# A change to a kernel

A Trainium2 kernel in Tile. Each change is traced through the code before it is run; then its result is given, and at the end why.

## The inputs

From the reference program:

~~~python
D_MODEL = 1024
BATCH = 1
SEQ = 256
DEPTH = 1
DEC_BATCH = 1
DEC_SEQ = 512
PAST_LEN = 128
RW = D_MODEL // 2
RN = 64
RH = RW // RN
DECAY_LORA = 64
AAA_LORA = 64
GATE_LORA = 160
GN_EPS = 64e-5
GW = D_MODEL - RW
GH = 4
GV = GW // GH
GK = GV // 2
GK_LORA = 16
GATE_NORM = 16.0
CHUNK = 64
GLA_EPS = 1e-5
R_COLS = 3 * RW + 2 * DECAY_LORA + 2 * AAA_LORA + GATE_LORA
G_COLS = 2 * GH * GK + GH * GV + GK_LORA + GH * GV
N_IN = R_COLS + G_COLS
N_MEM = 256
X_HEADS = 4
X_HD = D_MODEL // X_HEADS
D_FF = 4 * D_MODEL
NORM_EPS = 1e-6
kernel_name = 'hymba_rwkv7_gla_sandwich_encoder'
~~~

The reference program's inputs, by name, type and shape:

~~~text
x_prompt: float32 [1, 256, 1024]
x_sample: float32 [1, 512, 1024]
mem_prompt: float32 [1, 256, 1024]
mem_sample: float32 [1, 256, 1024]
g_mix_pre: float32 [1, 1024]
w_in: float32 [1, 1024, 3504]
mu_prev: float32 [1, 1952]
mu_next: float32 [1, 1952]
w0_f: float32 [1, 512]
w2_f: float32 [1, 64, 512]
w0_b: float32 [1, 512]
w2_b: float32 [1, 64, 512]
a0_f: float32 [1, 512]
a2_f: float32 [1, 64, 512]
a0_b: float32 [1, 512]
a2_b: float32 [1, 64, 512]
g2: float32 [1, 160, 512]
k_k: float32 [1, 512]
k_a: float32 [1, 512]
r_k: float32 [1, 8, 64]
lnx_w: float32 [1, 512]
lnx_b: float32 [1, 512]
gk2_f: float32 [1, 16, 256]
gkb_f: float32 [1, 256]
gk2_b: float32 [1, 16, 256]
gkb_b: float32 [1, 256]
gla_norm_w: float32 [1, 128]
w_out: float32 [1, 1024, 1024]
g_mix_post: float32 [1, 1024]
g_x_pre: float32 [1, 1024]
g_mem: float32 [1, 1024]
wq_x: float32 [1, 1024, 1024]
wkv_x: float32 [1, 1024, 2048]
wo_x: float32 [1, 1024, 1024]
g_x_post: float32 [1, 1024]
g_ffn_pre: float32 [1, 1024]
w_ff1: float32 [1, 1024, 4096]
w_ff2: float32 [1, 4096, 1024]
g_ffn_post: float32 [1, 1024]
~~~

## The kernel

This version passes the check below. Parts that the changes do not touch are left out, as marked.

~~~python
from contextlib import ExitStack
import concourse.bass as bass
import concourse.tile as tile
from concourse import mybir
from concourse.masks import make_identity
from concourse._compat import with_exitstack
F32 = mybir.dt.float32
F32R = mybir.dt.float32r
AF = mybir.ActivationFunctionType
ALU = mybir.AluOpType
PSUM = bass.MemoryType.PSUM
DRAM = bass.MemoryType.DRAM
PE = mybir.EngineType.PE
P = 128
D = 1024
KD = 8
T = 768
SEQS = ((0, 512), (512, 256))
NCH = 12
# ... lines 20 to 22 left out
WBUFS = 4
# ... lines 24 to 27 left out
def kernel_body(ctx: ExitStack, tc: tile.TileContext, I, y_prompt, y_sample):
# ... lines 29 to 33 left out
    def dma(out, in_):
        return nc.sync.dma_start(out=out, in_=in_)
# ... lines 36 to 41 left out
                reason="psum group order",
            )
        return ins
    x_in = (I["x_sample"][0], I["x_prompt"][0])
    y_out = (y_sample[0], y_prompt[0])
    def x_rows(i):
        return x_in[0][i * P:(i + 1) * P, :] if i < 4 else x_in[1][(i - 4) * P:(i - 3) * P, :]
    def y_rows(i):
        return y_out[0][i * P:(i + 1) * P, :] if i < 4 else y_out[1][(i - 4) * P:(i - 3) * P, :]
# ... lines 51 to 57 stand in the diff
        return ps.tile([P, 512], F32, tag="d", bufs=2, name=name)
    def psm(name):
        return ps.tile([P, 512], F32, tag="m", bufs=2, name=name)
    def psc(name):
        return ps.tile([P, 512], F32, tag="c", bufs=3, name=name)
    def psn(name):
        return ps.tile([P, 512], F32, tag="n", bufs=1, name=name)
    turn = [0]
    def pst(name):
        turn[0] += 1
        return (psc, psn)[turn[0] % 2](name)
    psy = psc
    hT_hi = hp.tile([P, KD, T], F32R, tag="hh", name="hT_hi")
    hT_lo = hp.tile([P, KD, T], F32R, tag="hl", name="hT_lo")
    rk_cm = tc.tile_pool(name="rk", bufs=1, reuse_waits="tile")
    rk = rk_cm.__enter__()
    lp_cm = tc.tile_pool(name="lp", bufs=1, reuse_waits="tile")
    lp = lp_cm.__enter__()
    ident = cp.tile([P, P], F32, name="ident")
    make_identity(nc, ident)
# ... lines 78 to 89 left out
    def tri_mask(name, cmps):
        m = cp.tile([P, 2, 64], F32, name=name)
        pool.memset(m, 1.0)
        for d, step in enumerate((1, -1)):
# ... lines 94 to 97 left out
    def bc(ap, n):
        return ap.unsqueeze(1).broadcast_to([ap.shape[0], n, ap.shape[1]])
    def fl(ap):
        return ap.rearrange("p a b -> p (a b)")
    def bl(ap, n):
        return ap.unsqueeze(2).broadcast_to([ap.shape[0], ap.shape[1], n])
    HS = (slice(0, 64), slice(64, 128))
# ... lines 105 to 109 left out
    def split(hi, lo, src, lo_eng=None):
        if lo_eng is pool:
            pool.tensor_copy(out=hi, in_=src)
        else:
            act.activation(out=hi, in_=src, func=AF.Copy)
        (lo_eng or pool).tensor_tensor(out=lo, in0=src, in1=hi, op=ALU.subtract)
    nraw = [0]
    def load_split(src, hi, lo, lo_eng=None):
        for c0 in range(0, src.shape[-1], 256):
            cs = slice(c0, min(c0 + 256, src.shape[-1]))
            with tc.high_priority():
                raw = wp.tile([P, 256], F32, tag=("wr", "wh", "wl")[nraw[0] % 3], bufs=WBUFS, name="raw")[:, 0:cs.stop - c0]
                nraw[0] += 1
                dma(raw, src[:, cs])
                split(hi[:, cs], lo[:, cs], raw, lo_eng)
    def load_split2(src, hi, lo, lo_eng=None):
        for c0 in range(0, src.shape[-1], 512):
            cs = slice(c0, min(c0 + 512, src.shape[-1]))
            with tc.high_priority():
                raw = lo[:, cs].bitcast(F32)
                dma(raw, src[:, cs])
                split(hi[:, cs], lo[:, cs], raw, lo_eng)
    def rstd_of(sp, src, eps, n, tag, junk=None):
        if junk is None:
            junk = sp.tile([P, n], F32, tag=tag + "j", bufs=1, name="junk")
        ss = sp.tile([P, 1], F32, tag=tag + "s", bufs=4, name="ss")
        act.activation(out=junk, in_=src, func=AF.Square, accum_out=ss)
        ms = sp.tile([P, 1], F32, tag=tag + "m", bufs=4, name="ms")
        pool.tensor_scalar(out=ms, in0=ss, scalar1=1.0 / n, scalar2=eps, op0=ALU.mult, op1=ALU.add)
        rs = sp.tile([P, 1], F32, tag=tag + "r", bufs=4, name="rs")
        pool.tensor_tensor(out=rs, in0=ms, in1=neg_half, op=ALU.pow)
        return rs
    def gain_row(sp, name, tag="grow"):
        g = sp.tile([P, D], F32, tag=tag, bufs=1, name="grow")
        dma(g, I[name].broadcast_to([P, D]))
        return g
    def pre_norm(sp, xt, tag, g, xn=None, junk=None):
        rs = rstd_of(sp, xt, 1e-6, D, tag, junk)
        if xn is None:
            xn = sp.tile([P, D], F32, tag=tag + "xn", bufs=2, name="xn")
        dve.scalar_tensor_tensor(out=xn, in0=xt, scalar=rs, in1=g, op0=ALU.mult, op1=ALU.mult)
        return xn
    def half_to_channels(xn, half, i, hi, lo, psf=psm):
        ts_ = slice(i * P, (i + 1) * P)
        k0 = half * 4
        pt = psf("ptr")
        blocks = [x[:, k:k + P] for x in xn for k in range(0, x.shape[-1], P)]
        for k, b in enumerate(blocks):
            pe.transpose(out=pt[:, k * P:(k + 1) * P], in_=b, identity=ident)
        pt = pt.rearrange("p (k x) -> p k x", k=4)
        act.activation(out=hi[:, k0:k0 + 4, ts_], in_=pt, func=AF.Copy)
        dve.tensor_tensor(out=lo[:, k0:k0 + 4, ts_], in0=pt, in1=hi[:, k0:k0 + 4, ts_], op=ALU.subtract)
    def to_channels(xn, i, hi, lo):
        for half in range(2):
            half_to_channels([xn[:, half * 512:half * 512 + 512]], half, i, hi, lo)
    def load_block(parts, m, kd=KD, tag="w", kg=2, bufs=WBUFS, raw_bufs=WBUFS, pool_=None):
        sp = pool_ or wp
        res = []
        for k0 in range(0, kd, kg):
            with tc.high_priority():
                raw = sp.tile([P, kg, m], F32, tag=tag + "r", bufs=raw_bufs, name="wraw")
                for src, c0 in parts:
                    dma(raw[:, :, c0:c0 + src.shape[-1]], src[k0 * P:(k0 + kg) * P, :].rearrange("(k p) c -> p k c", p=P))
                hi = sp.tile([P, kg, m], F32R, tag=tag + "h", bufs=bufs, name="whi")
                lo = sp.tile([P, kg, m], F32R, tag=tag + "l", bufs=bufs, name="wlo")
                split(hi, lo, raw)
                res += [(hi[:, k, :], lo[:, k, :]) for k in range(kg)]
        return res
    def load_into(parts, m, hi, lo):
        his, los = ([t[:, k, :] for t in ts for k in range(t.shape[1])] for ts in (hi, lo))
        n = hi[0].shape[1]
        for k0 in range(0, KD, 2):
            raw = wp.tile([P, 2, m], F32, tag=("wr", "wh", "wl")[nraw[0] % 3], bufs=WBUFS, name="wraw")
# ... lines 183 to 188 left out
    def mm3(out, pairs):
        n = 3 * len(pairs)
        i = 0
        for (ah, al), (bh, bl) in pairs:
            for a, b in ((ah, bh), (ah, bl), (al, bh)):
                pe.matmul(out=out, lhsT=a, rhs=b, start=(i == 0), stop=(i == n - 1))
                i += 1
    def channels_product(w, m, hi, lo, seqs=SEQS, wc0=0):
        res = []
        for c0, n in seqs:
            pd = psd("pd")
            mm3(pd[0:m, 0:n], [((wh[:, wc0:wc0 + m], wl[:, wc0:wc0 + m]),
                                (hi[:, k, c0:c0 + n], lo[:, k, c0:c0 + n])) for k, (wh, wl) in enumerate(w)])
            res.append((c0, n, pd))
        return res
# ... lines 204 to 214 left out
        xts[i] = lp.tile([P, D], F32, tag="lo", bufs=6, name=f"xt{i}")
# ... lines 216 to 218 left out
    def small_load(i):
# ... lines 220 to 229 left out
        small_w.append((w, m, lp.tile([m, T], F32, name=f"small{i}")))
# ... lines 231 to 233 left out
    rows = lp.tile([P, P], F32, name="rows")
# ... lines 235 to 247 left out
    def shift_evac(res, mu, dst, m=P):
        for c0, n, pd in res:
# ... lines 250 to 257 left out
    with tc.high_priority(offset=9000):
# ... lines 259 to 276 left out
    g_mix = lp.tile([P, D], F32, tag="grow", name="g_mix")
# ... lines 278 to 285 left out
    def small_part(i, part):
        w, m, st = small_w[i]
        c0 = (512, 0, 256)[part]
        pd = small_ps[i][:, c0:c0 + 256] if part else psn("pd")[:, 0:256]
# ... lines 290 to 326 left out
    gz = dp.tile([4, P, T], F32, name="gz")
# ... lines 328 to 344 left out
    def to_places(dst, src, d):
        src = src.rearrange("p (q c) x -> p q (c x)", c=2) if len(src.shape) == 3 else             src.rearrange("p (q c) h x -> p q (c h x)", c=2)
# ... lines 347 to 353 left out
    def rk_(tag, shape=None):
        return rk.tile(shape or [P, T], F32, tag=tag, name=tag)
    def rkv_block(p, i, dst):
        c0, mu = ((512, 4), (0, 0), (1024, 8))[i]
# ... lines 358 to 378 left out
        c0 = (1952, 2208, 2992, 2464)[g] + i * P
        w = load_block([(w_cols(c0, P), 0)], P)
        ot = hp.tile([P, T], F32, tag="gd", bufs=2, name="gd")
        for c, n, pd in channels_product(w, P, hT_hi, hT_lo):
# ... lines 383 to 388 left out
    if True:
# ... lines 390 to 403 left out
        def halves(name, t, lo_eng=None):
            hi = lp.tile(list(t.shape), F32R, name=f"{name}_hi")
            lo = lp.tile(list(t.shape), F32R, name=f"{name}_lo")
# ... lines 407 to 421 left out
        with tc.high_priority(offset=3000):
            for p in range(4):
                cs = slice(p * P, (p + 1) * P)
                for kind in (0, 2):
                    ots = [lp.tile([P, T], F32, tag="lo", bufs=6, name="lo_t") for _ in range(2)]
# ... lines 427 to 437 left out
                ots = [lp.tile([P, T], F32, tag="lo", bufs=6, name="lo_t") for _ in range(2)]
# ... lines 439 to 464 left out
    mp_cm = tc.tile_pool(name="mp", bufs=1, reuse_waits="tile")
# ... lines 466 to 471 left out
        tdz.append(mp.tile([P, NCH, 32], F32, name=f"tdz{d}"))
# ... lines 473 to 480 left out
    def pt_(tag, bufs=1):
        return mp.tile([P, T], F32, tag=tag, bufs=bufs, name=tag)
    def v3(ap, lo=0, hi=P):
        return ap[lo:hi, :].rearrange("p (c t) -> p c t", t=64)
    def head_sums(src, fn, psf=psn, seqs=SEQS):
        for c0, n in seqs:
# ... lines 487 to 506 left out
        kd = st["kds"] if d == 0 else wc
# ... lines 508 to 528 left out
        for c0, n in ((0, 8), (8, 4)):
# ... lines 530 to 598 left out
        st = dict(p=p, k=k_)
        with tc.high_priority(offset=2000):
# ... lines 601 to 604 left out
        with tc.high_priority(offset=2000):
            inverses(sts[p])
    def joined(p):
        with tc.high_priority(offset=6000):
# ... lines 609 to 650 left out
    with tc.tile_pool(name="gp", bufs=1, reuse_waits="tile") as gp:
# ... lines 652 to 656 left out
        def gla_head(h):
            qs, ks, z, vn = (slot_(4 * (h % 2) + i) for i in range(4))
# ... lines 659 to 691 left out
            at = ks.rearrange("p (c x t) -> p c x t", x=2, t=64)
# ... lines 693 to 719 left out
            for c0, n in ((0, 4), (8, 2)):
                for par in range(2):
                    pt = psm("gds").rearrange("p (c e) -> p c e", e=P)
                    cs = [c0 + par + 2 * i for i in range(n)]
                    rs = slice(par * 64, par * 64 + 64)
# ... lines 725 to 733 left out
            for c0, n in SEQS:
                po = psy("go")
                prev = None
                for c in range(0, n, P):
                    for j in range(2):
                        cc, tk = (c0 + c) // 64 + j, slice(c0 + c + 64 * j, c0 + c + 64 * j + 64)
# ... lines 740 to 782 left out
    mq1_cm = tc.tile_pool(name="mq1", bufs=1, reuse_waits="tile")
# ... lines 784 to 820 left out
    def step(st, x, j, pc):
        (xv, a_, bkt, rbk, tp), sl, us = at_step(x, j)
        first = x != 1 and j == 0
# ... lines 824 to 827 left out
        for i, u in enumerate(us):
            for h, hs in enumerate(HS):
                rs = HS[1 - h] if first else slice(0, P)
# ... lines 831 to 845 left out
        if nxt:
# ... lines 847 to 849 left out
            t1 = mq1.tile([P, 2, 64], F32, tag="t1", bufs=3, name="t1")
# ... lines 851 to 875 left out
    def finish(st, seqs=SEQS, tiles=None, mixed=None):
# ... lines 877 to 880 left out
        cs = slice(a, b)
        head_sums(pa, lambda c0, n, pt: dve.scalar_tensor_tensor(
            out=pa[:, c0:c0 + n], in0=pt[:, 0:n], scalar=-1.0 / 64, in1=pa[:, c0:c0 + n], op0=ALU.mult, op1=ALU.add), psm, seqs)
        act.activation(out=pb[:, cs], in_=pa[:, cs], func=AF.Square)
        head_sums(pb, lambda c0, n, pt: act.activation(
            out=pb[:, c0:c0 + n], in_=pt[:, 0:n], func=AF.Ln, bias=eps_gn, scale=1.0 / 64), psm, seqs)
        act.activation(out=pb[:, cs], in_=pb[:, cs], func=AF.Exp, scale=-0.5)
        dve.scalar_tensor_tensor(out=pa[:, cs], in0=pa[:, cs], scalar=cvc("lnx_w", p), in1=pb[:, cs], op0=ALU.mult, op1=ALU.mult)
        dma(bon[:, cs], bond[p][:, cs])
        dve.scalar_tensor_tensor(out=pa[:, cs], in0=bon[:, cs], scalar=cvc("lnx_b", p), in1=pa[:, cs], op0=ALU.add, op1=ALU.add)
        dma(gt[:, cs], lora[p, 4][:, cs])
        dve.tensor_tensor(out=pa[:, cs], in0=pa[:, cs], in1=gt[:, cs], op=ALU.mult)
        if mixed:
            split(mixed[0][:, cs], mixed[1][:, cs], pa[:, cs], dve)
        else:
            dma(mixd[p], pa)
    def memory():
        hi, lo = (mq2.tile([P, KD, 512], F32R, name=n) for n in ("mem_hi", "mem_lo"))
        res = [(hi[:, k, :], lo[:, k, :]) for k in range(KD)]
        for k in range(KD):
            load_split(memd[k], *res[k])
        return res
    def memory_block(mem, b):
        w = load_block([(wkv[:, b * P:(b + 1) * P], 0)], P)
        pd, prev = psd("pd"), None
        for k, (wh, wl) in enumerate(w):
            for i, (x, y) in enumerate(((wh, mem[k][0]), (wh, mem[k][1]), (wl, mem[k][0]))):
                for c0 in (0, 256):
                    prev = order_after(pe.matmul(
                        out=pd[:, c0:c0 + 256], lhsT=x, rhs=y[:, c0:c0 + 256],
                        start=(k + i + c0 == 0), stop=(k + i + c0 == KD + 257)), prev)
        if b >= KD:
            ot = mq2.tile([P, 512], F32, tag="mo", bufs=1, name="mo")
            with tc.high_priority():
                act.activation(out=ot, in_=pd, func=AF.Copy)
            pd = psd("kvt")
            for j in range(4):
                pe.transpose(out=pd[:, j * P:(j + 1) * P], in_=ot[:, j * P:(j + 1) * P], identity=ident)
        ot = mq2.tile([P, 512], F32, tag="mo", bufs=1, name="mo")
        with tc.high_priority():
            act.activation(out=ot, in_=pd, func=AF.Copy)
        if b < KD:
            dma(kvk[b], ot)
        else:
            dma(kvv[:, :, (b - KD) * P:(b - KD + 1) * P].rearrange("j p e -> p j e"),
# ... lines 926 to 929 left out
    def prods(p, gs):
        if 0 <= p < 4:
            with tc.high_priority(offset=3000):
                for g in gs:
                    products(sts[p], g)
    def stage(q):
        jobs = []
        if q:
            jobs.append((sts[q - 1], 1))
        if q < 4:
            sts[q]["ya"] = yas[q % 3]
            jobs += [(sts[q], 0), (sts[q], 2)]
        pcs = [psc("rec") for _ in jobs]
        for j in range(4):
            with tc.high_priority(offset=4000):
                for (st, x), pc in zip(jobs, pcs):
# ... lines 946 to 954 left out
    hp_cm.__exit__(None, None, None)
    mq2_cm = tc.tile_pool(name="mq2", bufs=1, reuse_waits="tile")
    mq2 = mq2_cm.__enter__()
# ... lines 958 to 967 left out
    with tc.high_priority(offset=2000):
        finish(sts[0])
    joined(3)
    for q in (2, 3):
        stage(q)
        with tc.high_priority(offset=2000):
# ... lines 974 to 979 left out
    planes += [mp.tile([P, T], F32R, tag=t, bufs=4 if t == "lsb" else n, name="mix_" + t)
               for t, n in (("wa", 1), ("wb", 1), ("wc", 1), ("r", 1), ("kds", 1), ("kk", 2), ("px", 1), ("tt0", 1), ("tt1", 1),
                            ("lsb", 2)) for _ in range(n)]
    mix = {k: (planes[2 * i], planes[2 * i + 1]) for i, k in enumerate(order)}
    mo = [mp.tile([P, T], F32, tag="lsb", bufs=4, name="mo") for _ in range(2)]
    tiles = (mq2.tile([P, T], F32, tag="fb", name="fb"), *mo)
    with tc.high_priority(offset=2000):
        finish(sts[3], SEQS[1:], tiles, mix[3])
    stage(4)
# ... lines 989 to 995 stand in the diff
    planes = []
    for n in ("snf", "sqf"):
        t = mp.tile([P, 2, 512], F32R, tag=n, name="w_" + n)
        planes += [t[:, 0, :], t[:, 1, :]]
    for g in (0, 4, 1, 5):
        t = mq1.tile([P, 5, 512], F32R, tag=f"pl{g}", name=f"w_pl{g}")
        planes += [t[:, i, :] for i in range(5)]
    planes += [mq1.tile([P, 512], F32R, tag="bkg", bufs=3, name="w_bkg") for _ in range(3)]
# ... lines 1004 to 1006 left out
    for i, k in enumerate(order):
        pl = planes[4 * i:4 * i + 4]
        wt[k] = pl[0:2], pl[2:4]
        for half in range(2):
            load_split(I["w_out"][0][k * P:(k + 1) * P, half * 512:half * 512 + 512], wt[k][0][half], wt[k][1][half],
                       lo_eng=dve)
    x1d = dp.tile([T, D], F32, name="x1d")
    x2d = dp.tile([T, D], F32, name="x2d")
    def load_half(sp, w, c0, kd=KD, kg=2, bufs=4):
        return load_block([(w[:, c0:c0 + 512], 0)], 512, kd=kd, tag="W", kg=kg, bufs=bufs, raw_bufs=2, pool_=sp)
    def tokens_product(w, hi, lo, i, kd=KD):
        pd = psd("pd")
        ts_ = slice(i * P, (i + 1) * P)
        mm3(pd, [((hi[:, k, ts_], lo[:, k, ts_]), w[k]) for k in range(kd)])
        return pd
    CS = (slice(0, 512), slice(512, D))
    def rstd(sp, ss):
        ms = sp.tile([P, 1], F32, tag="ms2", bufs=2, name="ms2")
        pool.tensor_scalar(out=ms, in0=ss[:, 0:1], scalar1=ss[:, 1:2], scalar2=1e-6, op0=ALU.add, op1=ALU.add)
# ... lines 1026 to 1038 stand in the diff
        hl = hp.tile([P, KD, T], F32R, tag="hl", name="hT_lo")
        for i in range(6):
            ts_ = slice(i * P, (i + 1) * P)
            res, mo, xn = rows()
            for r_, cs in zip(res, CS):
                dma(r_, res_rows(i)[:, cs])
            ss = sp.tile([P, 2], F32, tag="ss2", bufs=2, name="ss2")
            for half in range(2):
                pd = (psd, psy)[i % 2]("po")
                mm3(pd, [((h[k][0][:, ts_], h[k][1][:, ts_]), (wt[k][0][half], wt[k][1][half])) for k in wt])
                with tc.high_priority():
                    act.activation(out=mo[half], in_=pd, func=AF.Square, scale=1.0 / 32, accum_out=ss[:, half:half + 1])
                    dve.tensor_tensor(out=mo[half], in0=pd, in1=g[:, CS[half]], op=ALU.mult)
            with tc.high_priority():
                rs = rstd(sp, ss)
                ss = sp.tile([P, 2], F32, tag="ss3", bufs=2, name="ss3")
                for half, cs in enumerate(CS):
                    dve.scalar_tensor_tensor(out=res[half], in0=mo[half], scalar=rs, in1=res[half], op0=ALU.mult, op1=ALU.add)
                    dma(xd[ts_, cs], res[half])
                    act.activation(out=mo[half], in_=res[half], func=AF.Square, scale=1.0 / 32, accum_out=ss[:, half:half + 1])
                rs = rstd(sp, ss)
                for half, cs in enumerate(CS):
                    w = 512 // len(xn[half])
                    for j, x in enumerate(xn[half]):
                        qs = slice(j * w, j * w + w)
                        dve.scalar_tensor_tensor(out=x, in0=res[half][:, qs], scalar=rs, in1=gp[:, cs][:, qs],
                                                 op0=ALU.mult, op1=ALU.mult)
                    half_to_channels(xn[half], half, i, hh, hl)
        return hh, hl
    g_post = mp.tile([P, D], F32, tag="sxf", name="g_post")
    dma(g_post, I["g_mix_post"].broadcast_to([P, D]))
    with tc.tile_pool(name="op1", bufs=1, reuse_waits="tile") as op1:
        g_pre = gain_row(op1, "g_x_pre")
        xn = [[op1.tile([P, 512], F32, name="xn")], [t[:, 512:T] for t in mo]]
        mo = [t[:, 0:512] for t in mo]
        def rows():
            return ((rk.tile([P, T], F32, tag="k", name="res0")[:, 0:512], mq1.tile([P, T], F32, tag="ya0", name="res1")[:, 0:512]), mo, xn)
        hT_hi, hT_lo = out_projection(op1, wt, mix, x_rows, rows, g_post, x1d, g_pre)
    mq1_cm.__exit__(None, None, None)
    mp_cm.__exit__(None, None, None)
    rk_cm.__exit__(None, None, None)
    wq = I["wq_x"][0]
    with tc.tile_pool(name="ao", bufs=1, reuse_waits="tile") as ao:
        oh = ao.tile([P, KD, T], F32R, name="oh")
        ol = ao.tile([P, KD, T], F32R, name="ol")
        ap_cm = tc.tile_pool(name="ap", bufs=2, reuse_waits="tile")
        ap = ap_cm.__enter__()
        def queries(h):
            qh = ap.tile([P, 2, T], F32R, tag="qh", name="qh")
            ql = ap.tile([P, 2, T], F32R, tag="ql", name="ql")
            for b in range(2):
                w = load_block([(wq[:, (2 * h + b) * P:(2 * h + b + 1) * P], 0)], P)
                for c0, n, pd in channels_product(w, P, hT_hi, hT_lo):
                    with tc.high_priority():
                        act.activation(out=qh[:, b, c0:c0 + n], in_=pd[:, 0:n], func=AF.Copy)
                        dve.tensor_tensor(out=ql[:, b, c0:c0 + n], in0=pd[:, 0:n], in1=qh[:, b, c0:c0 + n], op=ALU.subtract)
            return qh, ql
        ahead_q = queries(0)
        wo = {}
        for h in range(4):
            (kh, kl), (vh, vl) = [[ap.tile([P] + sh, F32R, tag=t + x, bufs=1, name=t + x) for x in "hl"]
                                  for t, sh in (("k", [2, 512]), ("v", [4, 256]))]
            for i in range(4):
                raw = ap.tile([P, 512], F32, tag="kvr", bufs=2, name="kvr")
                if i < 2:
                    dma(raw, kvk[2 * h + i])
                    split(kh[:, i, :], kl[:, i, :], raw)
                else:
                    raw = raw.rearrange("p (j e) -> p j e", e=256)
                    js = slice(2 * i - 4, 2 * i - 2)
                    dma(raw, kvv[js, :, h * 256:(h + 1) * 256].rearrange("j p e -> p j e"))
                    split(vh[:, js, :], vl[:, js, :], raw)
# ... lines 1111 to 1117 stand in the diff
                for i in range(c0 // P, (c0 + n) // P):
                    tk = slice(i * P, (i + 1) * P)
                    pm = pst("xs")
                    mm3(pm[:, 0:256], [((qh[:, b, tk], ql[:, b, tk]), (kh[:, b, ms], kl[:, b, ms])) for b in range(2)])
                    mx = ap.tile([P, 1], F32, tag="mx", bufs=4, name="mx")
                    dve.tensor_reduce(out=mx, in_=pm[:, 0:256], axis=mybir.AxisListType.X, op=ALU.max)
                    nm = ap.tile([P, 1], F32, tag="nm", bufs=4, name="nm")
                    pool.tensor_scalar(out=nm, in0=mx, scalar1=-X_SCALE, scalar2=None, op0=ALU.mult)
                    pr = ap.tile([P, 256], F32, tag="pr", bufs=6, name="pr")
                    sm = ap.tile([P, 1], F32, tag="sm", bufs=4, name="sm")
                    act.activation(out=pr, in_=pm[:, 0:256], func=AF.Exp, scale=X_SCALE, bias=nm, accum_out=sm)
# ... lines 1129 to 1131 left out
                    pts.append(pr)
                th = ap.tile([P, 2, 512], F32R, tag="th", bufs=1, name="th")
                tl = ap.tile([P, 2, 512], F32R, tag="tl", bufs=1, name="tl")
                for m in range(2):
                    pt = psm("xt")
                    for j, pr in enumerate(pts):
                        pe.transpose(out=pt[:, j * P:(j + 1) * P], in_=pr[:, m * P:(m + 1) * P], identity=ident)
                    act.activation(out=th[:, m, 0:n], in_=pt[:, 0:n], func=AF.Copy)
                    dve.tensor_tensor(out=tl[:, m, 0:n], in0=pt[:, 0:n], in1=th[:, m, 0:n], op=ALU.subtract)
                for e in range(2):
                    es = slice(e * P, (e + 1) * P)
                    pm = psy("xo")
                    mm3(pm[:, 0:n], [((vh[:, 2 * s_ + m, es], vl[:, 2 * s_ + m, es]), (th[:, m, 0:n], tl[:, m, 0:n]))
                                     for m in range(2)])
                    act.activation(out=oh[:, 2 * h + e, c0:c0 + n], in_=pm[:, 0:n], func=AF.Copy)
# ... lines 1147 to 1199 stand in the diff
    'gk2_f', 'gkb_f', 'gk2_b', 'gkb_b', 'gla_norm_w', 'w_out', 'g_mix_post', 'g_x_pre', 'g_mem',
    'wq_x', 'wkv_x', 'wo_x', 'g_x_post', 'g_ffn_pre', 'w_ff1', 'w_ff2', 'g_ffn_post',
]
_OUTS = [(1, 256, 1024), (1, 512, 1024)]
def kernel(**inputs):
    import numpy as np
    import concourse.bacc as bacc
    from concourse.bass_utils import run_bass_kernel_spmd
    nc = bacc.Bacc("TRN2", target_bir_lowering=False, num_devices=1)
    arrays, aps = {}, {}
    for name in _INS:
        a = np.ascontiguousarray(inputs[name])
        arrays[f"in_{name}_dram"] = a
        aps[name] = nc.dram_tensor(f"in_{name}_dram", a.shape, mybir.dt.from_np(a.dtype), kind="ExternalInput").ap()
    outs = [nc.dram_tensor(f"out_{i}_dram", shape, F32, kind="ExternalOutput").ap() for i, shape in enumerate(_OUTS)]
# ... lines 1215 to 1218 left out
~~~

## The check

Each version is built for the chip and then run in the instruction-level simulator with its race detector on. The run must end, and the outputs must be finite and agree with the reference within bounds. A version can fail by a data race, a semaphore race, a deadlock, NaN or inf, wrong values, a read of memory that it has not written, or a refusal by the build. The simulator fills memory that was never written with NaN and refuses most reads of bytes that still belong to an earlier tile. Tile gives a tile its slot at its first write; tiles of one tag take their slots in the order in which the code first writes them, while other ready work may be reordered; a deadlock over slots is found when the kernel is built. The race detector takes semaphore waits and drains, with what follows from them, as order. Queue order serves between TensorE's matmuls and transposes, except in the row-tile case below; on another engine it does not order a compute instruction's write after an earlier compute instruction's read, whatever the distance. It also counts as data races, when nothing orders them, two engines on one PSUM bank and 32-partition quadrant, reads included; two matmuls from different row tiles of one tiling mode into one bank and quadrant; and two Pool instructions in which different Q7 cores both read or both write the same 16 partitions, the cores being counted from each operand's start partition. A wait on an engine's compute instruction covers its earlier compute instructions. Most reads of SBUF or PSUM bytes last written under another tensor's name are refused, padding included.

## Change 1, to the kernel above

~~~diff
--- before.py
+++ after.py
@@ -51,7 +51,8 @@
     cp = ctx.enter_context(tc.tile_pool(name="cp", bufs=1, reuse_waits="tile"))
     hp_cm = tc.tile_pool(name="hp", bufs=1, side="right", reuse_waits="tile")
     hp = hp_cm.__enter__()
-    wp = ctx.enter_context(tc.tile_pool(name="wp", bufs=2, reuse_waits="tile"))
+    wp_cm = tc.tile_pool(name="wp", bufs=2, reuse_waits="tile")
+    wp = wp_cm.__enter__()
     dp = ctx.enter_context(tc.tile_pool(name="dp", bufs=1, space=DRAM))
     ps = ctx.enter_context(tc.tile_pool(name="ps", bufs=1, space=PSUM))
     def psd(name):
@@ -989,7 +990,8 @@
     with tc.high_priority(offset=4000):
         finish(sts[3], SEQS[:1], tiles, mix[3])
     mq2_cm.__exit__(None, None, None)
-    hp = ctx.enter_context(tc.tile_pool(name="hp2", bufs=1, side="right", reuse_waits="tile"))
+    hp_cm = tc.tile_pool(name="hp2", bufs=1, side="right", reuse_waits="tile")
+    hp = hp_cm.__enter__()
     for k in order:
         if k != 3:
             load_split(mixd[k], *mix[k], lo_eng=pool)
@@ -1026,13 +1028,12 @@
         rs = sp.tile([P, 1], F32, tag="rs2", bufs=2, name="rs2")
         pool.tensor_tensor(out=rs, in0=ms, in1=neg_half, op=ALU.pow)
         return rs
-    def load_rows(sp, w, ks):
+    def load_rows(sp, w, half, ks):
         res = {}
         for k in ks:
-            hi = sp.tile([P, D], F32R, name=f"W_hi{k}")
-            lo = sp.tile([P, D], F32R, name=f"W_lo{k}")
-            load_split(w[k * P:(k + 1) * P, :], hi, lo)
-            res[k] = (hi[:, 0:512], hi[:, 512:D]), (lo[:, 0:512], lo[:, 512:D])
+            hi, lo = (sp.tile([P, 512], F32R, name=f"W_{x}{k}{half}") for x in ("hi", "lo"))
+            load_split(w[k * P:(k + 1) * P, CS[half]], hi, lo)
+            res[k] = hi, lo
         return res
     def out_projection(sp, wt, h, res_rows, rows, g, xd, gp):
         hh = hp.tile([P, KD, T], F32R, tag="hh", name="hT_hi")
@@ -1111,7 +1112,7 @@
             qh, ql = ahead_q
             if h < 3:
                 ahead_q = queries(h + 1)
-                wo.update(load_rows(ao, I["wo_x"][0], range(2 * h, min(2 * h + 2, 4))))
+                wo.update(load_rows(ao, I["wo_x"][0], 0, range(3 * h, min(3 * h + 3, KD))))
             for s_, (c0, n) in enumerate(SEQS):
                 ms = slice(s_ * 256, s_ * 256 + 256)
                 pts = []
@@ -1147,53 +1148,285 @@
                     dve.tensor_tensor(out=ol[:, 2 * h + e, c0:c0 + n], in0=pm[:, 0:n], in1=oh[:, 2 * h + e, c0:c0 + n],
                                       op=ALU.subtract)
         ap_cm.__exit__(None, None, None)
+        hp_cm.__exit__(None, None, None)
+        hb_cm = tc.tile_pool(name="hb", bufs=1, side="right", reuse_waits="tile")
+        hb = hb_cm.__enter__()
+        blk = [[[hb.tile([P, 4, 384], F32R, name=f"h{x}{j}{l}") for x in "hl"] for l in range(2)] for j in range(2)]
         with tc.tile_pool(name="op2", bufs=1, reuse_waits="tile") as op2:
-            wo.update(load_rows(op2, I["wo_x"][0], range(4, KD)))
-            g_post, g_pre = gain_row(op2, "g_x_post"), gain_row(op2, "g_ffn_pre", "gpre")
-            def rows():
-                ts = [op2.tile([P, D], F32, tag=t, bufs=2, name=t) for t in ("res", "mo")]
-                res, mo = [(t[:, 0:512], t[:, 512:D]) for t in ts]
-                return res, mo, [[m] for m in mo]
-            hT_hi, hT_lo = out_projection(op2, wo, [(oh[:, k, :], ol[:, k, :]) for k in range(KD)],
-                                          lambda i: x1d[i * P:(i + 1) * P, :], rows, g_post, x2d, g_pre)
-    with tc.tile_pool(name="fp", bufs=1, reuse_waits="tile") as fp:
-        acc = fp.tile([P, 6, D], F32, name="acc")
-        g = gain_row(fp, "g_ffn_post")
-        for f in range(8):
-            uh = fp.tile([P, 4, T], F32R, tag="uh", bufs=2, name="uh")
-            ul = fp.tile([P, 4, T], F32R, tag="ul", bufs=2, name="ul")
-            for b in range(4):
-                w = load_block([(I["w_ff1"][0][:, (4 * f + b) * P:(4 * f + b + 1) * P], 0)], P)
-                for c0, n, pd in channels_product(w, P, hT_hi, hT_lo):
-                    rl = fp.tile([P, 512], F32, tag="rl", bufs=2, name="rl")
-                    act.activation(out=rl[:, 0:n], in_=pd[:, 0:n], func=AF.Relu)
-                    act.activation(out=uh[:, b, c0:c0 + n], in_=rl[:, 0:n], func=AF.Square)
-                    dve.tensor_tensor(out=rl[:, 0:n], in0=rl[:, 0:n], in1=rl[:, 0:n], op=ALU.mult)
-                    pool.tensor_tensor(out=ul[:, b, c0:c0 + n], in0=rl[:, 0:n], in1=uh[:, b, c0:c0 + n], op=ALU.subtract)
-            ws = [load_half(fp, I["w_ff2"][0][f * 512:(f + 1) * 512, :], half * 512, kd=4) for half in range(2)]
-            for half, i in ((h, i) for h in range(2) for i in range(6)) if f < 7 else ((h, i) for i in range(6) for h in range(2)):
-                if f == 7 and not half:
-                    ss = fp.tile([P, 2], F32, tag="ss2", bufs=2, name="ss2")
-                    res = fp.tile([P, D], F32, tag="res", bufs=2, name="res")
+            wo2 = load_rows(op2, I["wo_x"][0], 1, range(KD))
+            def gain_half(name, half, tag):
+                g_ = op2.tile([P, 512], F32, tag=tag, name="ghalf")
+                dma(g_, I[name][:, CS[half]].broadcast_to([P, 512]))
+                return g_
+            g_post = [gain_half("g_x_post", 0, "gA"), gain_half("g_x_post", 1, "gB")]
+            g_pre = [gain_half("g_ffn_pre", 0, "gC")]
+            mo0, sums = [], []
+            for i in range(6):
+                ts_ = slice(i * P, (i + 1) * P)
+                pd = (psd, psy)[i % 2]("po")
+                mm3(pd, [((oh[:, k, ts_], ol[:, k, ts_]), wo[k]) for k in range(KD)])
+                ss = op2.tile([P, 2], F32, tag="ss2", bufs=6, name="ss2")
+                mo = op2.tile([P, 512], F32, tag="mo0", bufs=6, name="mo0")
+                with tc.high_priority():
+                    act.activation(out=mo, in_=pd, func=AF.Square, scale=1.0 / 32, accum_out=ss[:, 0:1])
+                    dve.tensor_tensor(out=mo, in0=pd, in1=g_post[0], op=ALU.mult)
+                mo0.append(mo)
+                sums.append(ss)
+            g_pre.append(gain_half("g_ffn_pre", 1, "gA"))
+            for i in range(6):
+                ts_ = slice(i * P, (i + 1) * P)
+                res = op2.tile([P, D], F32, tag="res", bufs=2, name="res")
+                dma(res, x1d[ts_, :])
+                mo = mo0[i], op2.tile([P, 512], F32, tag="mo1", bufs=2, name="mo1")
+                pd = (psd, psy)[i % 2]("po")
+                mm3(pd, [((oh[:, k, ts_], ol[:, k, ts_]), wo2[k]) for k in range(KD)])
+                ss = sums[i]
+                with tc.high_priority():
+                    act.activation(out=mo[1], in_=pd, func=AF.Square, scale=1.0 / 32, accum_out=ss[:, 1:2])
+                    dve.tensor_tensor(out=mo[1], in0=pd, in1=g_post[1], op=ALU.mult)
+                    rs = rstd(op2, ss)
+                    ss = op2.tile([P, 2], F32, tag="ss3", bufs=2, name="ss3")
+                    for half, cs in enumerate(CS):
+                        dve.scalar_tensor_tensor(out=res[:, cs], in0=mo[half], scalar=rs, in1=res[:, cs], op0=ALU.mult, op1=ALU.add)
+                        dma(x2d[ts_, cs], res[:, cs])
+                        act.activation(out=mo[half], in_=res[:, cs], func=AF.Square, scale=1.0 / 32, accum_out=ss[:, half:half + 1])
+                    rs = rstd(op2, ss)
+                    for half, cs in enumerate(CS):
+                        dve.scalar_tensor_tensor(out=mo[half], in0=res[:, cs], scalar=rs, in1=g_pre[half],
+                                                 op0=ALU.mult, op1=ALU.mult)
+                        pt = psm("ptr")
+                        for k in range(4):
+                            pe.transpose(out=pt[:, k * P:(k + 1) * P], in_=mo[half][:, k * P:(k + 1) * P], identity=ident)
+                        pt = pt.rearrange("p (k x) -> p k x", k=4)
+                        hi, lo = (x[:, :, i % 3 * P:i % 3 * P + P] for x in blk[half][i // 3])
+                        act.activation(out=hi, in_=pt, func=AF.Copy)
+                        dve.tensor_tensor(out=lo, in0=pt, in1=hi, op=ALU.subtract)
+    wp_cm.__exit__(None, None, None)
+    LEFT = ("12", "11", "s1", "s2", "s4", "s3", "22")
+    RIGHT = ("21", "11", "t1", "t2", "22", "t3", "t4")
+    ud = dp.tile([8, 7, P, T], F32, name="ud")
+    with tc.tile_pool(name="f1", bufs=1, reuse_waits="tile") as f1, tc.tile_pool(name="fw", bufs=1, reuse_waits="tile") as fw:
+        def sub(out, a, b):
+            dve.tensor_tensor(out=out, in0=a, in1=b, op=ALU.subtract)
+        def stage_tile(tag, name):
+            return f1.tile([P, 2, 384], F32, tag="u" + tag, name=name)
+        class Weights:
+            count = 0
+            def __init__(self, layer, f):
+                self.layer, self.f, self.t = layer, f, {}
+            def raw(self, ij):
+                t = fw.tile([P, 1024], F32, tag=f"w{ij}{self.f % 2}", name=f"w{ij}")
+                i, j = int(ij[0]) - 1, int(ij[1]) - 1
+                if self.layer == 1:
+                    src = I["w_ff1"][0][j * 512:j * 512 + 512, self.f * 512 + i * 256:self.f * 512 + i * 256 + 256]
+                else:
+                    src = I["w_ff2"][0][self.f * 512 + i * 256:self.f * 512 + i * 256 + 256, j * 512:j * 512 + 512]
+                dma(t.rearrange("p (k c) -> p k c", c=src.shape[1]), src.rearrange("(k p) c -> p k c", p=P))
+                self.t[ij] = t
+            def temp(self, name):
+                self.t[name] = fw.tile([P, 1024], F32, tag="w" + ("s1" if name in ("s1", "t3") else "s2"), name="w" + name)
+                return self.t[name]
+            def get(self, name):
+                t = self.t
+                if self.layer == 1:
+                    if name == "s1":
+                        dve.tensor_tensor(out=self.temp("s1"), in0=t["21"], in1=t["22"], op=ALU.add)
+                    elif name == "s2":
+                        sub(self.temp("s2"), t["s1"], t["11"])
+                    elif name == "s4":
+                        sub(t["12"], t["12"], t["s2"])
+                        t["s4"] = t["12"]
+                    elif name == "s3":
+                        sub(t["21"], t["11"], t["21"])
+                        t["s3"] = t["21"]
+                else:
+                    if name == "t1":
+                        sub(self.temp("t3"), t["22"], t["12"])
+                        sub(t["12"], t["12"], t["11"])
+                        t["t1"] = t["12"]
+                    elif name == "t2":
+                        sub(self.temp("t2"), t["22"], t["t1"])
+                    elif name == "t4":
+                        sub(t["21"], t["21"], t["t2"])
+                        t["t4"] = t["21"]
+                n = Weights.count % 4
+                Weights.count += 1
+                hi, lo = (fw.tile([P, 1024], F32R, tag=f"w{x}{n}", name=f"w{x}") for x in "hl")
+                split(hi, lo, t[name])
+                c = 256 if self.layer == 1 else 512
+                return [x.rearrange("p (k c) -> p k c", c=c) for x in (hi, lo)]
+        def accumulate(out, pairs, first, last):
+            n = 3 * len(pairs)
+            i = 0
+            for (ah, al), (bh, bl) in pairs:
+                for a, b in ((ah, bh), (ah, bl), (al, bh)):
+                    pe.matmul(out=out, lhsT=a, rhs=b, start=first and i == 0, stop=last and i == n - 1,
+                              skip_group_check=True)
+                    i += 1
+        bank = [0]
+        def psz(name):
+            bank[0] += 1
+            return (psd, psm, psd, psm, psn)[bank[0] % 5](name)
+        weights = {}
+        for f in range(2):
+            weights[f] = Weights(1, f)
+        for f, ij in ((0, "12"), (0, "11")):
+            weights[f].raw(ij)
+        jobs = [(0, 0), (0, 1), (1, 0), (1, 1)] + [(f, n) for f in (0, 1) for n in range(2, 7)]
+        jobs += [(f, n) for f in range(2, 8) for n in range(7)]
+        ready = {}
+        def prepare(f, n):
+            w = weights.setdefault(f, Weights(1, f))
+            for ij in {0: ("12", "11"), 1: ("21", "22")}.get(n, ()):
+                if ij not in w.t:
+                    w.raw(ij)
+            ready[f, n] = w.get(LEFT[n])
+        for job in jobs[:3]:
+            prepare(*job)
+        h = {"11": blk[0][0], "21": blk[1][0], "22": blk[1][1], "t1": blk[0][1]}
+        for t in ("t2", "t3", "t4"):
+            h[t] = [f1.tile([P, 4, 384], F32R, tag=t + x, name=t + x) for x in "hl"]
+        fl32 = {}
+        for q in range(2):
+            ks = slice(2 * q, 2 * q + 2)
+            for ij, (j, l) in {"12": (0, 1), "11": (0, 0), "22": (1, 1), "21": (1, 0)}.items():
+                fl32[ij, q] = stage_tile({"12": "a", "11": "b", "22": "c", "21": "d"}[ij] + str(q), "hsum")
+        def both(q, ij, j, l):
+            ks = slice(2 * q, 2 * q + 2)
+            dve.tensor_tensor(out=fl32[ij, q], in0=blk[j][l][0][:, ks, :], in1=blk[j][l][1][:, ks, :], op=ALU.add)
+        def halves_of(t, q, src, lo_eng):
+            ks = slice(2 * q, 2 * q + 2)
+            split(h[t][0][:, ks, :], h[t][1][:, ks, :], src, lo_eng)
+        for q in range(2):
+            both(q, "11", 0, 0)
+        for q in range(2):
+            both(q, "12", 0, 1)
+            sub(fl32["11", q], fl32["12", q], fl32["11", q])
+            halves_of("t1", q, fl32["11", q], dve)
+        for q in range(2):
+            both(q, "22", 1, 1)
+            sub(fl32["12", q], fl32["22", q], fl32["12", q])
+            sub(fl32["22", q], fl32["22", q], fl32["11", q])
+            halves_of("t2", q, fl32["22", q], dve)
+        for q in range(2):
+            halves_of("t3", q, fl32["12", q], dve)
+            both(q, "21", 1, 0)
+            sub(fl32["21", q], fl32["21", q], fl32["22", q])
+            halves_of("t4", q, fl32["21", q], dve)
+        state = {}
+        for at, (f, n) in enumerate(jobs):
+            if at + 3 < len(jobs):
+                prepare(*jobs[at + 3])
+            wh, wl = ready.pop((f, n))
+            bh, bl = h[RIGHT[n]]
+            st = state.setdefault(f, {})
+            for ct in range(2):
+                if n == 1:
+                    st["x", ct] = psc("fx")
+                if n in (0, 2):
+                    st["z", ct] = psz("fz")
+                pd = st["z" if n in (0, 2, 4) else "x", ct][:, 0:384]
+                cs = slice(ct * P, ct * P + P)
+                accumulate(pd, [((wh[:, k, cs], wl[:, k, cs]), (bh[:, k, :], bl[:, k, :])) for k in range(4)],
+                           n < 3, n in (0, 4, 6))
+                with tc.high_priority():
+                    if n in (0, 2, 3):
+                        if ct == 0:
+                            st[n] = stage_tile("k" + "0 12"[n], "keep")
+                        act.activation(out=st[n][:, ct, :], in_=pd, func=AF.Copy)
+                    elif n == 6:
+                        if ct == 0:
+                            st["21"] = stage_tile("d0", "u21")
+                        act.activation(out=st["21"][:, ct, :], in_=pd, func=AF.Relu)
+                    else:
+                        ij, tag, other = {1: ("11", "a0", 0), 4: ("12", "b0", 3), 5: ("22", "c0", 2)}[n]
+                        if ct == 0:
+                            st[ij] = stage_tile(tag, "u" + ij)
+                        dve.tensor_tensor(out=st[ij][:, ct, :], in0=pd, in1=st[other][:, ct, :], op=ALU.add)
+            if n in (1, 4, 5):
+                u = st[{1: "11", 4: "12", 5: "22"}[n]]
+                act.activation(out=u, in_=u, func=AF.Relu)
+                act.activation(out=u, in_=u, func=AF.Square)
+            if n == 1:
+                dma(ud[f, 1], fl(u))
+            elif n == 5:
+                dma(ud[f, 6], fl(u))
+                s1, s2 = stage_tile("a1", "us1"), stage_tile("b1", "us2")
+                pool.tensor_tensor(out=s1, in0=st["12"], in1=u, op=ALU.add)
+                dma(ud[f, 2], fl(s1))
+                sub(s2, s1, st["11"])
+                dma(ud[f, 3], fl(s2))
+                sub(st["12"], st["11"], st["12"])
+                dma(ud[f, 5], fl(st["12"]))
+                st["s2"] = s2
+            elif n == 6:
+                u = st["21"]
+                act.activation(out=u, in_=u, func=AF.Square)
+                dma(ud[f, 0], fl(u))
+                s4 = stage_tile("c1", "us4")
+                sub(s4, u, st["s2"])
+                dma(ud[f, 4], fl(s4))
+        hb_cm.__exit__(None, None, None)
+        with tc.tile_pool(name="us", bufs=1, side="right", reuse_waits="tile") as us:
+            acc = [f1.tile([P, D], F32, tag=t, name="acc") for t in ("t2h", "t2l", "t3h", "t3l", "t4h", "t4l")]
+            g = us.tile([P, D], F32, name="grow")
+            jobs = [(c, n, s_) for c in range(4) for n in range(7) for s_ in (2 * c, 2 * c + 1)]
+            weights = {}
+            def prepare2(c, n, s_):
+                w = weights.setdefault(s_, Weights(2, s_))
+                for ij in {0: ("21", "11"), 1: ("12", "22")}.get(n, ()):
+                    w.raw(ij)
+                u = us.tile([P, T], F32, tag="ur", bufs=3, name="ur")
+                dma(u, ud[s_, n])
+                uh, ul = (us.tile([P, T], F32R, tag="u" + x, bufs=4, name="u" + x) for x in "hl")
+                split(uh, ul, u, lo_eng=None)
+                ready[s_, n] = [x.rearrange("p (k t) -> p k t", k=2) for x in (uh, ul)], w.get(RIGHT[n])
+            TO = ((0, 0, True), (0, 0, False), (3, 1, True), (0, 1, True), (0, 1, False), (3, 1, False), (3, 0, True))
+            sums = {}
+            def final(i, half):
+                o = acc[i][:, CS[half]]
+                if i not in sums:
+                    res = us.tile([P, D], F32, tag="res", bufs=2, name="res")
                     dma(res, x2d[i * P:(i + 1) * P, :])
-                pd = tokens_product(ws[half], uh, ul, i, kd=4)
-                o = acc[:, i, half * 512:half * 512 + 512]
-                if f == 0:
-                    act.activation(out=o, in_=pd, func=AF.Copy)
-                else:
-                    dve.tensor_tensor(out=o, in0=pd, in1=o, op=ALU.add)
-                if f == 7:
-                    with tc.high_priority():
-                        junk = fp.tile([P, 512], F32, tag="junk", bufs=1, name="junk")
-                        act.activation(out=junk, in_=o, func=AF.Square, scale=1.0 / 32, accum_out=ss[:, half:half + 1])
-                        dve.tensor_tensor(out=o, in0=o, in1=g[:, CS[half]], op=ALU.mult)
-                if f == 7 and half:
-                    with tc.high_priority():
-                        rs = rstd(fp, ss)
-                        for cs in CS:
-                            dve.scalar_tensor_tensor(out=res[:, cs], in0=acc[:, i, cs], scalar=rs, in1=res[:, cs],
-                                                     op0=ALU.mult, op1=ALU.add)
-                            dma(y_rows(i)[:, cs], res[:, cs])
+                    sums[i] = us.tile([P, 2], F32, tag="ss2", bufs=6, name="ss2"), res
+                ss, res = sums[i]
+                junk = us.tile([P, 512], F32, tag="junk", name="junk")
+                act.activation(out=junk, in_=o, func=AF.Square, scale=1.0 / 32, accum_out=ss[:, half:half + 1])
+                dve.tensor_tensor(out=o, in0=o, in1=g[:, CS[half]], op=ALU.mult)
+                if half == (1 if i < 3 else 0):
+                    rs = rstd(us, ss)
+                    for cs in CS:
+                        dve.scalar_tensor_tensor(out=res[:, cs], in0=acc[i][:, cs], scalar=rs, in1=res[:, cs],
+                                                 op0=ALU.mult, op1=ALU.add)
+                        dma(y_rows(i)[:, cs], res[:, cs])
+            for job in jobs[:3]:
+                prepare2(*job)
+            dma(g, I["g_ffn_post"].broadcast_to([P, D]))
+            banks = {}
+            for at, (c, n, s_) in enumerate(jobs):
+                if at + 3 < len(jobs):
+                    prepare2(*jobs[at + 3])
+                (uh, ul), (wh, wl) = ready.pop((s_, n))
+                for t in range(3):
+                    if s_ % 2 == 0 and n == 1:
+                        banks["x", t] = psc("gx")
+                    if s_ % 2 == 0 and n in (0, 2):
+                        banks["z", t] = psz("gz")
+                    pd = banks["z" if n in (0, 2, 4) else "x", t]
+                    tk = slice(t * P, t * P + P)
+                    accumulate(pd, [((uh[:, k, tk], ul[:, k, tk]), (wh[:, k, :], wl[:, k, :])) for k in range(2)],
+                               n < 3 and s_ % 2 == 0, n in (0, 4, 6) and s_ % 2 == 1)
+                    if s_ % 2:
+                        i, half, new = TO[n]
+                        i += t
+                        o = acc[i][:, CS[half]]
+                        with tc.high_priority():
+                            if c == 0 and new:
+                                act.activation(out=o, in_=pd, func=AF.Copy)
+                            else:
+                                dve.tensor_tensor(out=o, in0=pd, in1=o, op=ALU.add)
+                            if c == 3 and n in (1, 4, 5, 6):
+                                final(i, half)
 _INS = [
     'x_prompt', 'x_sample', 'mem_prompt', 'mem_sample', 'g_mix_pre', 'w_in', 'mu_prev', 'mu_next',
     'w0_f', 'w2_f', 'w0_b', 'w2_b', 'a0_f', 'a2_f', 'a0_b', 'a2_b', 'g2', 'k_k', 'k_a', 'r_k', 'lnx_w', 'lnx_b',
~~~

### Trace

1. Hunks, in order.
 - `wp` becomes a pool closed by hand after `ao`, and `hp2` is likewise closed by hand before `hb`.
 - `load_rows` now loads one 512-column half; the call in the head loop loads half 0 for rows `range(3 * h, min(3 * h + 3, KD))`.
 - The output projection for attention is rewritten as two passes: `mo0` (bufs 6), `mo1`, `res`, and results into `blk[half][token half]` in `hb`.
 - The feed-forward block becomes a seven-product scheme in two layers. It adds pools `f1`, `fw` and `us`, DRAM `ud`, PSUM tags d, m, n through `psz` and tag c through `psc`, and weight tags `wh0..3`/`wl0..3`.

2. `load_rows`: h = 0 gives rows 0..2, h = 1 gives 3..5, h = 2 gives 6 and 7. All eight keys of `wo` exist before `wo[k]` is read. `res[k] = hi, lo` matches the pair that `mm3` unpacks.

3. Projection: are the sums complete before `rstd`? Pass one writes `ss[:, 0:1]` per i, with six `ss2` slots; pass two writes `ss[:, 1:2]`. Both columns are written. `g_pre[1]` takes tag gA after the last read of `g_post[0]` in pass one, so that slot can be released. `blk[half][i // 3]` at column `i % 3 * P` covers 384 columns for i = 0..2 and again for 3..5. Every byte of `blk` is written before `both` reads it.

4. Space in this phase: `ao` 49152 + 32768; `op2` 32768 + 6144 + 12288 + 8192 + 4096 plus small columns; `hb` 49152; `wp` three tags of four slots at 1024, as far as printed, 12288. That is 206848 bytes before small columns, against about 212992 usable. The contents of `cp` are mostly left out, so the total cannot be formed. In the next phase `fw` 73728, `f1` 36864 + 33792 and `hb` 49152 make 193536, also before `cp`.

5. Algebra of layer 1. n = 0 puts A12·B21 in z; n = 1 puts A11·B11 in x, and their sum is block 11. n = 2 starts a new z with S1·T1; n = 3 adds S2·T2 to x. n = 4 adds S4·B22 to z, which plus keep 3 is block 12. n = 5 adds S3·T3 to x, which plus keep 2 is block 22. n = 6 adds A22·(B21 − T2) to x, block 21. `"0 12"[n]` gives 0, 1, 2 for n = 0, 2, 3. The signs agree with `get` and `halves_of`. `t1` over `blk[0][1]` is written only after `both(q, "12", 0, 1)` has read the same q.

6. Layer 2: the left operand is the transposed block, so `ud[f, 0]` must be block 21, `ud[f, 2]` 12 + 22, and `ud[f, 5]` 11 − 12. The stores match. `TO` sends x after n = 3 to (0, 1), z after n = 4 to the same place, and x after n = 6 to (3, 0). No wrong index appears.

7. Slots in layer 1. The job order is `[(0, 0), (0, 1), (1, 0), (1, 1)]`, then (0,2)..(0,6), then (1,2)..(1,6). Numbered: 0:(0,0), 1:(0,1), 2:(1,0), 3:(1,1), 4:(0,2), 5:(0,3), 6:(0,4), 7:(0,5), 8:(0,6). The line `if n == 1: st["x", ct] = psc("fx")` runs for both values of ct. Job 1 takes two tiles of tag c, and job 3 asks for two more. `psc` has `bufs=3`. Does anything free one in time?

8. Tile x of f = 0 is written by `pd = st["z" if n in (0, 2, 4) else "x", ct]` at n = 1, 3, 5 and 6, that is jobs 1, 5, 7 and 8. Its last read is the `AF.Relu` of n = 6. Neither f = 0 x tile can be released before job 8. The third slot goes to x of f = 1, ct = 0, which lives until (1,6). So the fourth tile, f = 1, ct = 1, cannot be first written before job 8 has run.

9. That alone need not stop the build, since other ready work may move ahead. Can jobs 4 to 8 pass job 3? `get` uses `n = Weights.count % 4` and tags `w{x}{n}` in `fw`, whose bufs is 1. Counts follow the job order, because `prepare(*jobs[at + 3])` is called in it: job 3 takes `wh3`/`wl3`, job 4 takes `wh0`, job 5 `wh1`, job 6 `wh2`, and job 7 `wh3`/`wl3` again.

10. Job 3's weight tile is read by the matmuls of ct = 0 and ct = 1: `cs = slice(ct * P, ct * P + P)` picks the columns of one tile. Its release therefore needs the ct = 1 matmuls. Those write the fourth tile of tag c, which waits for job 8's evacuation of an f = 0 x tile. Job 8 accumulates into x after job 7, and the release also needs job 7's accesses. Job 7's matmuls need the split into `wh3`, which waits for job 3's tile. The circle is closed: job 7 → `wh3` → job 3, ct = 1 → tag c → jobs 7 and 8.

11. Could order inside a tag break it? Tiles of `wh3` are first written in code order, so job 7 cannot precede job 3. In tag c, f = 0 takes its two slots in job 1, before job 3. No other tag is a substitute: `psz` uses d, m and n only.

12. A second circle was suspected at tag `ua0`: f = 1's block 11 waits for f = 0's, which is read at n = 5 by `sub(s2, s1, st["11"])`. By itself this only delays f = 1's evacuation. It adds to the blockage but is not needed for the cycle.

13. Layer 2, briefly: `ws1` has one slot, and the odd chunk's `t3` at n = 2 waits for the even chunk's `t3` split at n = 5. That split needs `wh2` from the even n = 3 matmuls, which go to the x banks and not to z. It may move ahead, so no cycle is shown there. `res` with bufs 2 and three tiles at n = 1 likewise waits only on work independent of it.

14. Weighing: algebra and indices hold. Space in the projection phase is tight but cannot be totalled. The cycle between tag c with three slots and `wh3` follows from printed lines on every schedule. The forecast is that the build finds a deadlock over slots.

Verdict before the run: it deadlocks (chance of passing: 6 in 100).

### Result

The version deadlocked.

~~~text
DeadlockException: Deadlock detected!
Tile w21_12506 (needed by I-12507, InstDMACopy from kernel.py::35) is waiting for a slot of tag 'w210' of pool 'fw' (bufs=1); all of that tag's slots are held by w21_12014.
Tile w12_12727 (needed by I-12728, InstDMACopy from kernel.py::35) is waiting for a slot of tag 'w121' of pool 'fw' (bufs=1); all of that tag's slots are held by w12_12022.
Tile w21_12764 (needed by I-12765, InstDMACopy from kernel.py::35) is waiting for a slot of tag 'w211' of pool 'fw' (bufs=1); all of that tag's slots are held by w21_12076.
Tile fx_12206 (needed by I-12207, InstMatmult from kernel.py::1263) is waiting for a slot of tag 'c' of pool 'ps' (bufs=3); all of that tag's slots are held by fx_12119, fx_12134, fx_12191.
Tile u11_12204 (needed by I-12205, InstTensorTensor from kernel.py::1345) is waiting for a slot of tag 'ua0' of pool 'f1' (bufs=1); all of that tag's slots are held by u11_12132.
Tile wh_12224 (needed by I-12226, InstActivation from kernel.py::115) is waiting for a slot of tag 'wh3' of pool 'fw' (bufs=1); all of that tag's slots are held by wh_12080.
Tile w11_12987 (needed by I-12988, InstDMACopy from kernel.py::35) is waiting for a slot of tag 'w110' of pool 'fw' (bufs=1); all of that tag's slots are held by w11_12471.
Tile wh_12405 (needed by I-12407, InstActivation from kernel.py::115) is waiting for a slot of tag 'wh0' of pool 'fw' (bufs=1); all of that tag's slots are held by wh_12257.
Tile w12_12985 (needed by I-12986, InstDMACopy from kernel.py::35) is waiting for a slot of tag 'w120' of pool 'fw' (bufs=1); all of that tag's slots are held by w12_12469.
Tile w11_13245 (needed by I-13246, InstDMACopy from kernel.py::35) is waiting for a slot of tag 'w111' of pool 'fw' (bufs=1); all of that tag's slots are held by w11_12729.
Tile w22_13024 (needed by I-13025, InstDMACopy from kernel.py::35) is waiting for a slot of tag 'w220' of pool 'fw' (bufs=1); all of that tag's slots are held by w22_12508.
[cut]
~~~

## Trying a fix

Steps 7 to 11 found it. `fx_12206`, the fourth tag `c` tile, waits behind `fx_12119`, `fx_12134` and `fx_12191`; `wh_12224` waits for `wh3`, held by `wh_12080`, job 3's weights. Step 12's `ua0` wait is `u11_12204`. The printed message is cut. Job (1, 1) must follow (0, 6).

~~~diff
--- before.py
+++ after.py
@@ -1273,5 +1273,5 @@
         for f, ij in ((0, "12"), (0, "11")):
             weights[f].raw(ij)
-        jobs = [(0, 0), (0, 1), (1, 0), (1, 1)] + [(f, n) for f in (0, 1) for n in range(2, 7)]
+        jobs = [(0, 0), (0, 1), (1, 0)] + [(0, n) for n in range(2, 7)] + [(1, n) for n in range(1, 7)]
         jobs += [(f, n) for f in range(2, 8) for n in range(7)]
         ready = {}
~~~

With (1, 1) ninth, both f = 0 x tiles and `ua0` can be released by earlier jobs. Job (1, 0) needs only z banks and `uk0`, free after (0, 1). The weight tags still rotate in job order, and no slot or byte is added. Layer 2's `ws1` and `ws2` waits look passable through work that can move ahead. The left-out part of `cp`, and a race or wrong value hidden by the deadlock, remain the risk. Chance of passing: 77 in 100.

The patched version passed the check.

The run confirms that moving (1, 1) behind (0, 6) lets the build finish and the check pass; it was not run on a chip. This cures the fault and gives up the overlap of (1, 1) with f = 0's products 2 to 6. "must follow (0, 6)" is too strong: a fourth bank for x would break this ring too, though the tags d, m, c and n already take all eight banks. "needs only z banks and `uk0`" is false: job (1, 0) also needs `wh2` and `wl2`.

## Why change 1 failed

The deciding rule is the check's: tiles of one tag are first written in code order, and a slot is free only after its tile's last use. An order in which a job waits for slots that only later jobs free cannot be built if those later jobs in turn wait for a slot that the first job holds. Before the change, `tokens_product` took one `psd` tile, finished its sum, and `acc` took it at once, so no product kept a bank open across other jobs.

On a chip. The build stops while the instructions are being ordered, so no program exists and nothing reaches a chip.

The trace in hindsight. The forecast was right. Steps 8 to 10 decided it: x of f = 0 is touched at jobs 1, 5, 7 and 8, count 7 % 4 gives `wh3`, and job 3's ct = 1 matmuls hold that tile. The sums in step 4 recount to 206848 and 193536 bytes; its total rested on the left-out contents of `cp`, and the passing build settles that the space suffices. Step 12 called the `ua0` wait unneeded for the ring, which agrees with the code; the patch removes both together, so no run tested it alone. Layer 2, with the doubts of step 13 over `ws1` and `res`, was left as it was, and the patched version passed.

To carry over. When a reordered job list interleaves two accumulations, count the accumulators live at once against the tag's `bufs`, then check whether a slot of any other tag, such as a rotating weight slot, forces the job that frees one to wait for the job that lacks one.
